# A change to a kernel

A Trainium2 kernel in Tile. Each change is traced through the code before it is run; then its result is given, and at the end why.

## The inputs

From the reference program:

~~~python
D_MODEL = 1024
BATCH = 1
SEQ = 256
DEPTH = 2
EPS = 1e-6
NEG_BIG = -1e30
CONV_A_WIDTH = D_MODEL
CONV_A_K = 3
ATTN_HEADS = 16
HEAD_DIM = 64
ATTN_WIDTH = ATTN_HEADS * HEAD_DIM
ROT_DIM = HEAD_DIM // 4
ROPE_THETA = 500000.0
DILATED_PATTERNS = ((128, 1), (512, 4), (2048, 16))
Q_BLOCK = 128
SSD_EXPAND = 2
SSD_WIDTH = SSD_EXPAND * D_MODEL
SSD_HEAD_DIM = 64
SSD_HEADS = SSD_WIDTH // SSD_HEAD_DIM
SSD_GROUPS = 4
SSD_STATE = 128
SSD_CONV_K = 5
SSD_CHUNK = 128
SSD_CONV_DIM = SSD_WIDTH + 2 * SSD_GROUPS * SSD_STATE
N_BRANCH = 3
D_FF = 4 * D_MODEL
IN_SIZES = (3 * CONV_A_WIDTH, 3 * ATTN_WIDTH, SSD_WIDTH, SSD_CONV_DIM, 2 * SSD_HEADS, N_BRANCH * D_MODEL)
D_IN_PROJ = 3 * CONV_A_WIDTH + 3 * ATTN_WIDTH + SSD_WIDTH + SSD_CONV_DIM + 2 * SSD_HEADS + N_BRANCH * D_MODEL
kernel_name = "hybrid_conv_dilattn_ssd_encoder"
_drawn_inputs = setup_inputs
def setup_inputs(seed: int = 0) -> dict:
    key = jax.random.key(seed)
    ks = jax.random.split(key, 20)
    f32 = jnp.float32
    nrm = lambda k, shape, scale: jax.random.normal(k, shape, f32) * scale
    x = jax.random.normal(ks[0], (BATCH, SEQ, D_MODEL), f32)
    offsets = jax.random.randint(ks[1], (BATCH, 1), 0, 1024, dtype=jnp.int32)
    positions = offsets + jnp.arange(SEQ, dtype=jnp.int32)[None, :]
    dt_init = jnp.exp(jax.random.uniform(ks[9], (DEPTH, 2, SSD_HEADS), f32, math.log(1e-3), math.log(1e-1)))
    return {
        "x": x,
        "positions": positions,
        "mix_norm_w": 1.0 + nrm(ks[2], (DEPTH, D_MODEL), 0.02),
        "w_in": nrm(ks[3], (DEPTH, D_MODEL, D_IN_PROJ), D_MODEL ** -0.5),
        "conv_a_w": nrm(ks[4], (DEPTH, CONV_A_K, CONV_A_WIDTH), CONV_A_K ** -0.5),
        "w_a_out": nrm(ks[5], (DEPTH, CONV_A_WIDTH, D_MODEL), CONV_A_WIDTH ** -0.5),
        "w_b_out": nrm(ks[6], (DEPTH, ATTN_WIDTH, D_MODEL), ATTN_WIDTH ** -0.5),
        "ssd_conv_w": nrm(ks[7], (DEPTH, SSD_CONV_K, SSD_CONV_DIM), SSD_CONV_K ** -0.5),
        "ssd_conv_b": nrm(ks[8], (DEPTH, SSD_CONV_DIM), 0.02),
        "ssd_a_log": jnp.log(jax.random.uniform(ks[10], (DEPTH, 2, SSD_HEADS), f32, 1.0, 16.0)),
        "ssd_dt_bias": dt_init + jnp.log(-jnp.expm1(-dt_init)),
        "ssd_d": 1.0 + nrm(ks[11], (DEPTH, SSD_HEADS), 0.02),
        "ssd_norm_w": 1.0 + nrm(ks[12], (DEPTH, SSD_WIDTH), 0.02),
        "w_c_out": nrm(ks[13], (DEPTH, SSD_WIDTH, D_MODEL), SSD_WIDTH ** -0.5),
        "w_o": nrm(ks[14], (DEPTH, D_MODEL, D_MODEL), D_MODEL ** -0.5),
        "mlp_norm_w": 1.0 + nrm(ks[15], (DEPTH, D_MODEL), 0.02),
        "w_ff1": nrm(ks[16], (DEPTH, D_MODEL, D_FF), D_MODEL ** -0.5),
        "w_ff2": nrm(ks[17], (DEPTH, D_FF, D_MODEL), D_FF ** -0.5),
        "final_norm_w": 1.0 + nrm(ks[18], (D_MODEL,), 0.02),
    }
def setup_inputs(seed=0):
    import zlib
    import numpy as np
    out = dict(_drawn_inputs(seed))
    spreads = {}
    factors = {'ssd_conv_b': 3.032, 'ssd_d': 8.0, 'ssd_norm_w': 4.662, 'final_norm_w': 2.91}
    for name, (base, spread) in spreads.items():
        noise = np.random.default_rng([zlib.crc32(name.encode()), seed]).standard_normal(out[name].shape)
        drawn = base * np.exp(spread * noise) if base else spread * noise
        out[name] = __import__('jax').numpy.asarray(drawn.astype(out[name].dtype))
    for name, factor in factors.items():
        out[name] = (out[name] * factor).astype(out[name].dtype)
    return out
~~~

## The kernel

This version passes the check below.

~~~python
import math
from contextlib import ExitStack
import numpy as np
import concourse.bass as bass
import concourse.tile as tile
from concourse import mybir
from concourse._compat import with_exitstack
F32 = mybir.dt.float32
F32R = mybir.dt.float32r
I32 = mybir.dt.int32
AF = mybir.ActivationFunctionType
ALU = mybir.AluOpType
PSUM = bass.MemoryType.PSUM
P = 128
D = 1024
S = 256
DEPTH = 2
KT = 8
HEADS = 16
FF = 4 * D
EPS = 1e-6
C_MIXW, C_MLPW, C_CONVA, C_SCW, C_SCB, C_SNW, C_SD, C_DTB, C_ALOG, C_SGN = (
    0, 8, 16, 40, 160, 184, 200, 216, 217, 218)
NSMALL = 219
K_ID, K_CNT, K_TRI, K_MSK, K_SEL, K_INVF, K_ROT, K_ROTC, K_RSGN = (
    0, 128, 640, 1152, 1408, 1472, 1473, 1474, 1475)
NCONST = 1476
SWAP = [j + 8 if j < 8 else j - 8 if j < 16 else j for j in range(32)]
TWO_PI = 2.0 * math.pi
PRIO_W = 300
def _bits(v, n):
    m, e = math.frexp(v)
    return math.ldexp(round(m * 2.0**n), e - n)
PI_1 = _bits(TWO_PI, 11)
PI_2 = _bits(TWO_PI - PI_1, 11)
PI_3 = TWO_PI - PI_1 - PI_2
@with_exitstack
def trunk_kernel(ctx: ExitStack, tc: tile.TileContext, xT, pos, wst, wdt, small, fin, consts, out):
    nc = tc.nc
    PE, ACT, DVE, POOL = nc.tensor, nc.scalar, nc.vector, nc.gpsimd
    cpool = ctx.enter_context(tc.tile_pool(name="cpool", bufs=1))
    b8 = ctx.enter_context(tc.tile_pool(name="b8", bufs=10))
    wraw = ctx.enter_context(tc.tile_pool(name="wraw", bufs=5))
    wspl = ctx.enter_context(tc.tile_pool(name="wspl", bufs=3))
    tmp = ctx.enter_context(tc.tile_pool(name="tmp", bufs=1))
    psp = ctx.enter_context(tc.tile_pool(name="psp", bufs=1, space=PSUM))
    x = cpool.tile([P, KT, S], F32, name="x")
    cst = cpool.tile([P, NCONST], F32, name="cst")
    sm = [cpool.tile([P, NSMALL], F32, name=f"sm{l}") for l in range(DEPTH)]
    finw = cpool.tile([P, KT], F32, name="finw")
    posi = cpool.tile([P, S], I32, name="posi")
    nc.scalar.dma_start(sm[0], small[0])
    nc.scalar.dma_start(cst, consts)
    nc.gpsimd.dma_start(posi, pos.to_broadcast([P, S]))
    nc.gpsimd.dma_start(sm[1], small[1])
    nc.gpsimd.dma_start(finw, fin)
    ident = cst[:, K_ID : K_ID + 128]
    cntm = cst[:, K_CNT : K_CNT + 512].rearrange("p (q k) -> p q k", q=2)
    tri = cst[:, K_TRI : K_TRI + 512].rearrange("p (j l) -> p j l", j=4)
    mskL = cst[:, K_MSK : K_MSK + 128]
    mskU = cst[:, K_MSK + 128 : K_MSK + 256]
    ones = cpool.tile([P, 2], F32, name="ones")
    nc.gpsimd.memset(ones, 1.0)
    epsc = cpool.tile([P, 1], F32, name="epsc")
    nc.gpsimd.memset(epsc, EPS)
    sel = cpool.tile([P, 64], F32R, name="sel")
    ACT.copy(sel, cst[:, K_SEL : K_SEL + 64])
    cosT = cpool.tile([P, S], F32, name="cosT")
    sinT = cpool.tile([P, S], F32, name="sinT")
    def bank(tag, bufs):
        return psp.tile([P, 512], F32, name=tag, tag=tag, bufs=bufs)
    class Stream:
        def __init__(self, n_pairs, src):
            self.src, self.n = src, 2 * n_pairs
            self.i = 0
        def _split(self, rawap):
            wh = wspl.tile([P, 1024], F32R, name="wh")
            wl = wspl.tile([P, 1024], F32R, name="wl")
            ACT.copy(wh, rawap)
            DVE.tensor_tensor(wl, rawap, wh.bitcast(F32), ALU.subtract)
            return wh, wl
        def next(self):
            with tc.high_priority(offset=PRIO_W):
                return self._next()
        def _next(self):
            raw = wraw.tile([P, 1024], F32, name="raw")
            nc.sync.dma_start(raw, self.src[self.i // 2][:, (self.i % 2) * 1024 : (self.i % 2) * 1024 + 1024])
            self.i += 1
            return self._split(raw)
    def split_to(dst_h, dst_l, src):
        ACT.copy(dst_h, src)
        DVE.tensor_tensor(dst_l, src, dst_h.bitcast(F32), ALU.subtract)
    def mm3(ps, w, r, kts, first, last):
        wh, wl = (t.rearrange("p (k c) -> p k c", k=8) for t in w)
        rh, rl = r
        n = len(kts)
        for i, kt in enumerate(kts):
            PE.matmul(ps, wh[:, i, :], rh[:, kt, :], start=first and i == 0, stop=False)
            PE.matmul(ps, wh[:, i, :], rl[:, kt, :], start=False, stop=False)
            PE.matmul(ps, wl[:, i, :], rh[:, kt, :], start=False, stop=last and i == n - 1)
    K8 = list(range(8))
    def chunk(st, ps, half, r):
        mm3(ps[:, half * 256 : half * 256 + 256], st.next(), r, K8, True, True)
    class Squares:
        def __init__(self):
            self.acc = None
        def add(self, c):
            sq = tmp.tile([P, 512], F32, name="sq", tag="t2", bufs=5)
            ACT.activation(sq, c, AF.Square)
            if self.acc is None:
                self.acc = tmp.tile([P, 512], F32, name="sqa", bufs=2)
                self.first = sq
                self.n = 1
            elif self.n == 1:
                DVE.tensor_tensor(self.acc, self.first, sq, ALU.add)
                self.n = 2
            else:
                DVE.tensor_tensor(self.acc, self.acc, sq, ALU.add)
        def mean(self, n, sqrt):
            ps = bank("pt", 1)
            for t in range(2):
                for h in range(2):
                    PE.matmul(ps[:, t : t + 1], self.acc[:, h * 256 + t * 128 : h * 256 + t * 128 + 128],
                              ones[:, 0:1], start=h == 0, stop=h == 1)
            ms = tmp.tile([P, 2], F32, name="ms", bufs=2)
            rs = tmp.tile([P, 2], F32, name="rs", bufs=2)
            if sqrt:
                ACT.activation(ms, ps[:, 0:2], AF.Sqrt, bias=epsc, scale=1.0 / n)
            else:
                DVE.tensor_scalar(ms, ps[:, 0:2], 1.0 / n, EPS, ALU.mult, ALU.add)
            DVE.reciprocal(rs, ms)
            return rs
    def scaled_split(dst, kt, wcol):
        h, lo = dst
        ACT.activation(h[:, kt, :], x[:, kt, :], AF.Copy, scale=wcol)
        DVE.scalar_tensor_tensor(lo[:, kt, :], x[:, kt, :], wcol, h[:, kt, :].bitcast(F32),
                                 ALU.mult, ALU.subtract)
    def bcast_tokens(rs, ps):
        for t in range(2):
            PE.matmul(ps[:, t * 128 : t * 128 + 128], rs[:, t : t + 1].to_broadcast([P, P]), ident,
                      start=True, stop=True)
    def rotary_tables():
        pf = tmp.tile([P, S], F32, name="pf", tag="rt0")
        DVE.tensor_copy(pf, posi)
        ang = tmp.tile([P, S], F32, name="ang", tag="rt1")
        DVE.tensor_scalar(ang, pf, cst[:, K_INVF : K_INVF + 1], None, ALU.mult)
        MAG = 1.5 * 2.0**23
        k = tmp.tile([P, S], F32, name="rk", tag="rt2")
        DVE.tensor_scalar(k, ang, 1.0 / TWO_PI, MAG, ALU.mult, ALU.add)
        DVE.tensor_scalar(k, k, MAG, None, ALU.subtract)
        kh = tmp.tile([P, S], F32, name="rkh", tag="rt3")
        MAG2 = MAG * 4096.0
        DVE.tensor_scalar(kh, k, MAG2, None, ALU.add)
        DVE.tensor_scalar(kh, kh, MAG2, None, ALU.subtract)
        kl = tmp.tile([P, S], F32, name="rkl", tag="rt0")
        DVE.tensor_tensor(kl, k, kh, ALU.subtract)
        for kk, c in ((kh, PI_1), (kl, PI_1), (kh, PI_2), (kl, PI_2), (k, PI_3)):
            DVE.scalar_tensor_tensor(ang, kk, -c, ang, ALU.mult, ALU.add)
        lim = 3.1415925
        DVE.tensor_scalar(ang, ang, lim, -lim, ALU.min, ALU.max)
        sn = tmp.tile([P, S], F32, name="sn", tag="rt2")
        ACT.activation(sn, ang, AF.Sin)
        DVE.tensor_scalar(sinT, sn, cst[:, K_RSGN : K_RSGN + 1], None, ALU.mult)
        DVE.scalar_tensor_tensor(ang, ang, -1.0, ang, ALU.mult, ALU.max)
        DVE.tensor_scalar(ang, ang, -1.0, math.pi / 2, ALU.mult, ALU.add)
        cs = tmp.tile([P, S], F32, name="cs", tag="rt3")
        ACT.activation(cs, ang, AF.Sin)
        DVE.tensor_scalar(cosT, cs, cst[:, K_ROT : K_ROT + 1], cst[:, K_ROTC : K_ROTC + 1], ALU.mult, ALU.add)
    def big(name, dt=F32R):
        return b8.tile([P, 8, 256], dt, name=name, tag="b8")
    def layer(l, xw, squares):
        prm = sm[l]
        def col(c, n=1):
            return prm[:, c : c + n]
        st = Stream(108, wst[l])
        bg = []
        def pump(n):
            while n > 0 and bg:
                try:
                    next(bg[0])
                    n -= 1
                except StopIteration:
                    bg.pop(0)
        rs = squares.mean(D, True)
        pn = bank("pt", 1)
        bcast_tokens(rs, pn)
        uh, ul = u = big("uh"), big("ul")
        for kt in range(KT):
            uf = tmp.tile([P, S], F32, name="uf", tag="cacc", bufs=2)
            DVE.scalar_tensor_tensor(uf, x[:, kt, :], col(C_MIXW + kt), pn[:, 0:256], ALU.mult, ALU.mult)
            split_to(uh[:, kt, :], ul[:, kt, :], uf)
        if l == 0:
            rotary_tables()
        v = big("v", F32)
        vv = v.rearrange("p a b -> p (a b)").rearrange("p (t c) -> p t c", t=2)
        for c in range(4):
            ps = bank("mm", 3)
            wA, wB = st.next(), st.next()
            for t in range(2):
                o_ = ps[:, t * 256 : t * 256 + 256]
                for kb, (wh, wl) in enumerate((wA, wB)):
                    whv = wh.rearrange("p (k c) -> p k c", k=4)
                    wlv = wl.rearrange("p (k c) -> p k c", k=4)
                    for k in range(4):
                        kt = 4 * kb + k
                        us = slice(t * 128, t * 128 + 128)
                        PE.matmul(o_, xw[0][:, kt, us], whv[:, k, :], start=kt == 0, stop=False)
                        PE.matmul(o_, xw[0][:, kt, us], wlv[:, k, :], start=False, stop=False)
                        PE.matmul(o_, xw[1][:, kt, us], whv[:, k, :], start=False, stop=kt == 7)
            for t in range(2):
                ACT.activation(vv[:, t, c * 256 : c * 256 + 256], ps[:, t * 256 : t * 256 + 256], AF.Copy,
                               scale=rs[:, t : t + 1])
        bh = big("bh")
        bl = big("bl")
        def attention(c, qk):
            po = None
            for j in range(2):
                rows = slice(j * 64, j * 64 + 64)
                sp = bank("s", 1)
                for t in range(2):
                    PE.matmul(sp[:, t * 256 : t * 256 + 256], qk[rows, 0, t * 128 : t * 128 + 128],
                              qk[rows, 1, :], start=True, stop=True)
                sc = tmp.tile([P, 2, 256], F32, name="sc", bufs=2)
                mx = tmp.tile([P, 2], F32, name="mx", bufs=2)
                den = tmp.tile([P, 2], F32, name="den", bufs=2)
                rden = tmp.tile([P, 2], F32, name="rden", bufs=2)
                for t in range(2):
                    DVE.tensor_tensor_reduce(sc[:, t, :], sp[:, t * 256 : t * 256 + 256], cntm[:, t, :],
                                             1.0, -3.0e38, ALU.add, ALU.max, mx[:, t : t + 1])
                DVE.tensor_scalar(mx, mx, -0.125, None, ALU.mult)
                pr = sc
                for t in range(2):
                    ACT.activation(pr[:, t, :], sc[:, t, :], AF.Exp, bias=mx[:, t : t + 1], scale=0.125,
                                   accum_out=den[:, t : t + 1])
                DVE.reciprocal(rden, den)
                for t in range(2):
                    DVE.tensor_scalar(pr[:, t, :], pr[:, t, :], rden[:, t : t + 1], None, ALU.mult)
                tp_ = bank("pt", 1)
                for kb in range(2):
                    for t in range(2):
                        PE.transpose(tp_[:, kb * 256 + t * 128 : kb * 256 + t * 128 + 128],
                                     pr[:, t, kb * 128 : kb * 128 + 128], ident)
                prt = tmp.tile([P, 512], F32, name="prt", bufs=2)
                ACT.copy(prt, tp_)
                if po is None:
                    po = bank("oy", 1)
                hd = 2 * c + j
                for kb in range(2):
                    PE.matmul(po[rows, 0:256], vv[:, kb, hd * 64 : hd * 64 + 64],
                              prt[:, kb * 256 : kb * 256 + 256], start=kb == 0, stop=kb == 1)
                if j == 0:
                    yield
            ACT.copy(bh[:, c, :], po[:, 0:256])
            DVE.tensor_tensor(bl[:, c, :], po[:, 0:256], bh[:, c, :].bitcast(F32), ALU.subtract)
            yield
        for c in range(8):
            ps = bank("mm", 3)
            for h in range(2):
                chunk(st, ps, h, u)
            psv = ps.rearrange("p (h s) -> p h s", h=2)
            qk = tmp.tile([P, 2, 256], F32, name="qk", bufs=2)
            sw = tmp.tile([P, 2, 256], F32, name="sw", tag="t2", bufs=5)
            cosb = cosT.unsqueeze(1).to_broadcast([P, 2, 256])
            sinb = sinT.unsqueeze(1).to_broadcast([P, 2, 256])
            DVE.tensor_tensor(qk, psv, cosb, ALU.mult)
            DVE.stream_shuffle(sw, psv, SWAP)
            DVE.tensor_tensor(sw, sw, sinb, ALU.mult)
            DVE.tensor_tensor(qk, qk, sw, ALU.add)
            bg.append(attention(c, qk))
            pump(1)
        rdt = wraw.tile([P, 1024], F32, name="raw")
        nc.sync.dma_start(rdt, wdt[l])
        wd = st._split(rdt)
        ps = bank("mm", 3)
        mm3(ps[:, 0:256], wd, u, K8, True, True)
        dtcol = tmp.tile([P, 1], F32, name="dtcol", bufs=2)
        ACT.activation(dtcol, col(C_ALOG), AF.Exp)
        DVE.tensor_tensor(dtcol, dtcol, col(C_SGN), ALU.mult)
        r_ = tmp.tile([P, S], F32, name="dt_r", tag="rt0")
        DVE.tensor_scalar(r_, ps[:, 0:256], col(C_DTB), None, ALU.add)
        ab = tmp.tile([P, S], F32, name="dt_ab", tag="rt1")
        DVE.scalar_tensor_tensor(ab, r_, -1.0, r_, ALU.mult, ALU.max)
        ex = tmp.tile([P, S], F32, name="dt_ex", tag="rt2")
        ACT.activation(ex, ab, AF.Exp, scale=-1.0)
        DVE.tensor_scalar(ab, ex, 2.0, None, ALU.add)
        rc = tmp.tile([P, S], F32, name="dt_rc", tag="rt3")
        DVE.reciprocal(rc, ab)
        z_ = ex
        DVE.tensor_tensor(z_, ex, rc, ALU.mult)
        w_ = tmp.tile([P, S], F32, name="dt_w", tag="rt1")
        DVE.tensor_tensor(w_, z_, z_, ALU.mult)
        pl = tmp.tile([P, S], F32, name="dt_p", tag="rt3")
        DVE.tensor_scalar(pl, w_, 1.0 / 15.0, None, ALU.mult)
        for c in (13.0, 11.0, 9.0, 7.0, 5.0, 3.0):
            DVE.scalar_tensor_tensor(pl, pl, 1.0 / c, w_, ALU.add, ALU.mult)
        DVE.scalar_tensor_tensor(pl, pl, 1.0, z_, ALU.add, ALU.mult)
        DVE.tensor_scalar(r_, r_, 0.0, None, ALU.max)
        DVE.scalar_tensor_tensor(pl, pl, 2.0, r_, ALU.mult, ALU.add)
        DVE.tensor_scalar(pl, pl, dtcol, None, ALU.mult)
        tp = bank("pt", 1)
        for t in range(2):
            PE.transpose(tp[:, t * 128 : t * 128 + 128], pl[:, t * 128 : t * 128 + 128], ident)
        tpv = tp[:, 0:256].rearrange("p (t c) -> p t c", t=2)
        dtt = tmp.tile([P, 2, 128], F32, name="dtt")
        DVE.tensor_scalar(dtt[:, :, 0:64], tpv[:, :, 0:64], 1.18e-38, None, ALU.max)
        DVE.tensor_copy(dtt[:, :, 64:128], tpv[:, :, 64:128])
        lnd = tmp.tile([P, 2, 64], F32, name="lnd")
        ACT.activation(lnd, dtt[:, :, 0:64], AF.Ln)
        pc = bank("pt", 1)
        pcv = pc[:, 0:128].rearrange("p (t c) -> p t c", t=2)
        for t in range(2):
            for d in range(2):
                PE.matmul(pcv[:, t, d * 32 : d * 32 + 32], tri[:, 2 * d + t, :],
                          dtt[:, t, 64 + d * 32 : 96 + d * 32], start=True, stop=True)
        cst2 = tmp.tile([P, 2, 128], F32, name="cum2")
        bs = tmp.tile([P, 2, 64], F32, name="bs")
        DVE.tensor_tensor(bs, lnd, pcv, ALU.subtract)
        chr_ = tmp.tile([P, 2, 64], F32R, name="chr")
        ACT.copy(chr_, pcv)
        DVE.tensor_copy(cst2[:, :, 0:64], chr_.bitcast(F32))
        DVE.tensor_tensor(cst2[:, :, 64:128], pcv, chr_.bitcast(F32), ALU.subtract)
        tp2 = bank("pt", 1)
        for t in range(2):
            PE.transpose(tp2[:, t * 128 : t * 128 + 128], cst2[:, t, :], ident)
        chl = tmp.tile([P, S], F32R, name="chl")
        ACT.copy(chl, tp2[:, 0:256])
        xs = [big(f"xs{i}", F32) for i in range(2)]
        def xsr(ct):
            return xs[ct // 8][:, ct % 8, :]
        def conv5(raw, wct, dst):
            acc = tmp.tile([P, S], F32, name="cacc", bufs=2)
            wc = C_SCW + 5 * wct
            DVE.tensor_scalar(acc, raw, col(wc + 2), col(C_SCB + wct), ALU.mult, ALU.add)
            for j in (0, 1, 3, 4):
                lo, hi = max(0, 2 - j), min(S, S + 2 - j)
                DVE.scalar_tensor_tensor(acc[:, lo:hi], raw[:, lo + j - 2 : hi + j - 2], col(wc + j),
                                         acc[:, lo:hi], ALU.mult, ALU.add)
            ACT.activation(dst, acc, AF.Silu)
        yb = {}
        def ssd_group(g, bc):
            xt = tmp.tile([P, 2, 512], F32, name="xt", bufs=1)
            for t in range(2):
                tx = bank("pt", 1)
                for j in range(4):
                    PE.transpose(tx[:, j * 128 : j * 128 + 128],
                                 xsr(4 * g + j)[:, t * 128 : 128 + t * 128], ident)
                ACT.copy(xt[:, t, :], tx)
            pb = bank("fb", 2)
            for t in range(2):
                PE.matmul(pb[:, t * 256 : t * 256 + 256], bc[:, 0, t * 128 : t * 128 + 128], bc[:, 1, :],
                          start=True, stop=True)
            cb = tmp.tile([P, 512], F32, name="cb", bufs=2)
            ACT.copy(cb, pb)
            yield
            for hp in range(4):
                ct = 4 * g + hp
                py = bank("oy", 1)
                for j in range(2):
                    h = 2 * ct + j
                    fb = bank("fb", 2)
                    PE.matmul(fb[:, 0:256], sel[:, h : h + 1].to_broadcast([P, P]), chl, start=True, stop=True)
                    PE.matmul(fb[:, 256:512], sel[:, 32 + h : 33 + h].to_broadcast([P, P]), chl,
                              start=True, stop=True)
                    lg = tmp.tile([P, 512], F32, name="lg", bufs=2)
                    for t in range(2):
                        sl_ = slice(t * 128, t * 128 + 128)
                        DVE.scalar_tensor_tensor(lg[:, sl_], fb[:, sl_], bs[:, t, h : h + 1], mskL,
                                                 ALU.add, ALU.add)
                        su = slice(256 + t * 128, 384 + t * 128)
                        DVE.scalar_tensor_tensor(lg[:, su], fb[:, su], bs[:, t, 32 + h : 33 + h], mskU,
                                                 ALU.add, ALU.add)
                    a = tmp.tile([P, 512], F32, name="a", bufs=2)
                    ACT.activation(a[:, 128:256], fb[:, 128:256], AF.Exp, bias=bs[:, 0, h : h + 1])
                    ACT.activation(a[:, 256:384], fb[:, 256:384], AF.Exp, bias=bs[:, 1, 32 + h : 33 + h])
                    ACT.activation(lg, lg, AF.Exp)
                    DVE.tensor_tensor(a.rearrange("p (q l) -> p q l", q=4)[:, 0::3, :],
                                      lg[:, 0:256].rearrange("p (q l) -> p q l", q=2),
                                      lg[:, 256:512].rearrange("p (q l) -> p q l", q=2), ALU.add)
                    DVE.tensor_tensor(a, a, cb, ALU.mult)
                    for t in range(2):
                        PE.matmul(py[j * 64 : j * 64 + 64, 0:256],
                                  xt[:, t, hp * 128 + j * 64 : hp * 128 + j * 64 + 64],
                                  a[:, t * 256 : t * 256 + 256], start=t == 0, stop=t == 1)
                    if j == 0:
                        yield
                xv = xsr(ct)
                DVE.scalar_tensor_tensor(xv, xv, col(C_SD + ct), py[:, 0:256], ALU.mult, ALU.add)
                yield
        for g in range(4):
            bc = tmp.tile([P, 2, 256], F32, name="bc", bufs=4)
            for q in range(3):
                ps = bank("mm", 3)
                for h in range(2):
                    chunk(st, ps, h, u)
                    pump(1)
                psv = ps.rearrange("p (h s) -> p h s", h=2)
                if q == 0:
                    ACT.copy(bc, psv)
                    conv5(bc[:, 0, :], 16 + g, bc[:, 0, :])
                    conv5(bc[:, 1, :], 20 + g, bc[:, 1, :])
                else:
                    c0 = 4 * g + 2 * (q - 1)
                    ACT.copy(xs[c0 // 8][:, c0 % 8 : c0 % 8 + 2, :], psv)
                    for h in range(2):
                        conv5(xsr(c0 + h), c0 + h, xsr(c0 + h))
            yb[g] = bc
        bg.extend(ssd_group(g, yb[g]) for g in range(4))
        ah = big("ah")
        al = big("al")
        for c2 in range(4):
            pss = []
            for q in range(3):
                ps = bank("mm", 3)
                for h in range(2):
                    chunk(st, ps, h, u)
                    pump(1)
                psv = ps.rearrange("p (h s) -> p h s", h=2)
                if q == 0:
                    bg_ = tmp.tile([P, 2, 256], F32, name="bga", tag="t2", bufs=5)
                    ACT.copy(bg_, psv)
                elif q == 1:
                    cg = tmp.tile([P, 2, 256], F32, name="cga", tag="t2", bufs=5)
                    ACT.copy(cg, psv)
                else:
                    cx = tmp.tile([P, 2, 256], F32, name="cx", tag="t2", bufs=5)
                    DVE.tensor_tensor(cx, psv, cg, ALU.mult)
                    ca = cg
                    for h in range(2):
                        wc = C_CONVA + 3 * (2 * c2 + h)
                        DVE.tensor_scalar(ca[:, h, :], cx[:, h, :], col(wc + 1), None, ALU.mult)
                        DVE.scalar_tensor_tensor(ca[:, h, 1:S], cx[:, h, 0 : S - 1], col(wc),
                                                 ca[:, h, 1:S], ALU.mult, ALU.add)
                        DVE.scalar_tensor_tensor(ca[:, h, 0 : S - 1], cx[:, h, 1:S], col(wc + 2),
                                                 ca[:, h, 0 : S - 1], ALU.mult, ALU.add)
                    DVE.tensor_tensor(ca, ca, bg_, ALU.mult)
                    split_to(ah[:, 2 * c2 : 2 * c2 + 2, :], al[:, 2 * c2 : 2 * c2 + 2, :], ca)
        mix = big("mix", F32)
        def gate(dst, npump):
            pg = bank("mm", 3)
            for h in range(2):
                chunk(st, pg, h, u)
                pump(npump)
            ACT.activation(dst, pg.rearrange("p (h s) -> p h s", h=2), AF.Tanh, scale=0.5)
        def branch(r, nkb, first, npump, gates=None):
            for c2 in range(4):
                if gates is None:
                    th = tmp.tile([P, 2, 256], F32, name="th", tag="t2", bufs=5)
                    gate(th, npump)
                else:
                    th = gates[:, 2 * c2 : 2 * c2 + 2, :]
                py = bank("mm", 3)
                for h in range(2):
                    o_ = py[:, h * 256 : h * 256 + 256]
                    for kb in range(nkb):
                        mm3(o_, st.next(), r[kb], K8, kb == 0, kb == nkb - 1)
                        pump(npump)
                pyv = py.rearrange("p (h s) -> p h s", h=2)
                m = mix[:, 2 * c2 : 2 * c2 + 2, :]
                if first:
                    DVE.scalar_tensor_tensor(m, th, 1.0, pyv, ALU.add, ALU.mult)
                else:
                    DVE.scalar_tensor_tensor(th, th, 1.0, pyv, ALU.add, ALU.mult)
                    DVE.tensor_tensor(m, m, th, ALU.add)
        branch([(ah, al)], 1, True, 1)
        branch([(bh, bl)], 1, False, 1)
        gc = big("gc", F32)
        for c2 in range(4):
            gate(gc[:, 2 * c2 : 2 * c2 + 2, :], 1)
        pump(1000)
        ch = [big(f"ch{i}") for i in range(2)]
        cl = [big(f"cl{i}") for i in range(2)]
        for g in range(4):
            xg = xs[g // 2][:, (4 * g) % 8 : (4 * g) % 8 + 4, :]
            for q in range(2):
                ps = bank("mm", 3)
                for h in range(2):
                    chunk(st, ps, h, u)
                sz = tmp.tile([P, 2, 256], F32, name="th", tag="t2", bufs=5)
                ACT.activation(sz, ps.rearrange("p (h s) -> p h s", h=2), AF.Silu)
                xq = xg[:, 2 * q : 2 * q + 2, :]
                DVE.tensor_tensor(xq, xq, sz, ALU.mult)
            sq = Squares()
            for q in range(2):
                sq.add(xg[:, 2 * q : 2 * q + 2, :])
            rs = sq.mean(512, True)
            pn = bank("pt", 1)
            bcast_tokens(rs, pn)
            for j in range(4):
                ct = 4 * g + j
                xv = xg[:, j, :]
                DVE.scalar_tensor_tensor(xv, xv, col(C_SNW + ct), pn[:, 0:256], ALU.mult, ALU.mult)
                split_to(ch[ct // 8][:, ct % 8, :], cl[ct // 8][:, ct % 8, :], xv)
        branch([(ch[0], cl[0]), (ch[1], cl[1])], 2, False, 0, gc)
        mh = big("mh")
        ml = big("ml")
        for c2 in range(4):
            m = mix[:, 2 * c2 : 2 * c2 + 2, :]
            hh = mh[:, 2 * c2 : 2 * c2 + 2, :]
            ACT.mul(hh, m, 0.5)
            DVE.scalar_tensor_tensor(ml[:, 2 * c2 : 2 * c2 + 2, :], m, 0.5, hh.bitcast(F32),
                                     ALU.mult, ALU.subtract)
        xm = big("xh"), big("xl")
        sq = Squares()
        for c2 in range(4):
            ps = bank("mm", 3)
            for h in range(2):
                chunk(st, ps, h, (mh, ml))
            xv = x[:, 2 * c2 : 2 * c2 + 2, :]
            DVE.tensor_tensor(xv, xv, ps.rearrange("p (h s) -> p h s", h=2), ALU.add)
            for kt in (2 * c2, 2 * c2 + 1):
                scaled_split(xm, kt, col(C_MLPW + kt))
            sq.add(xv)
        rs = sq.mean(D, False)
        pn = bank("pt", 1)
        bcast_tokens(rs, pn)
        r2 = tmp.tile([P, S], F32, name="r2", tag="rt0")
        ACT.copy(r2, pn[:, 0:256])
        sh = [big(f"sh{i}") for i in range(4)]
        sl = [big(f"sl{i}") for i in range(4)]
        for c2 in range(16):
            ps = bank("mm", 3)
            for h in range(2):
                chunk(st, ps, h, xm)
            r1 = tmp.tile([P, 2, 256], F32, name="th", tag="t2", bufs=5)
            ACT.activation(r1, ps.rearrange("p (h s) -> p h s", h=2), AF.Relu)
            hs = sh[c2 // 4][:, (2 * c2) % 8 : (2 * c2) % 8 + 2, :]
            ls = sl[c2 // 4][:, (2 * c2) % 8 : (2 * c2) % 8 + 2, :]
            ACT.activation(hs, r1, AF.Square)
            DVE.tensor_tensor(r1, r1, r1, ALU.mult)
            DVE.tensor_tensor(ls, r1, hs.bitcast(F32), ALU.subtract)
        r2b = r2.unsqueeze(1).to_broadcast([P, 2, 256])
        nxt = (big("xwh"), big("xwl")) if l + 1 < DEPTH else None
        squares = Squares()
        for c2 in range(4):
            ps = bank("mm", 3)
            for h in range(2):
                for kb in range(4):
                    mm3(ps[:, h * 256 : h * 256 + 256], st.next(), (sh[kb], sl[kb]), K8, kb == 0, kb == 3)
            t2 = tmp.tile([P, 2, 256], F32, name="th", tag="t2", bufs=5)
            DVE.tensor_tensor(t2, ps.rearrange("p (h s) -> p h s", h=2), r2b, ALU.mult)
            xv = x[:, 2 * c2 : 2 * c2 + 2, :]
            DVE.tensor_tensor(xv, xv, t2, ALU.add)
            if nxt:
                for kt in (2 * c2, 2 * c2 + 1):
                    scaled_split(nxt, kt, sm[l + 1][:, C_MIXW + kt : C_MIXW + kt + 1])
            squares.add(xv)
        return nxt, squares
    xw = big("xwh"), big("xwl")
    squares = Squares()
    for c2 in range(4):
        nc.sync.dma_start(x[:, 2 * c2 : 2 * c2 + 2, :], xT[:, 2 * c2 : 2 * c2 + 2, :])
        for kt in (2 * c2, 2 * c2 + 1):
            scaled_split(xw, kt, sm[0][:, C_MIXW + kt : C_MIXW + kt + 1])
        squares.add(x[:, 2 * c2 : 2 * c2 + 2, :])
    for l in range(DEPTH):
        xw, squares = layer(l, xw, squares)
    rs = squares.mean(D, True)
    pn = bank("pt", 1)
    bcast_tokens(rs, pn)
    for kt in range(KT):
        DVE.scalar_tensor_tensor(x[:, kt, :], x[:, kt, :], finw[:, kt : kt + 1], pn[:, 0:256],
                                 ALU.mult, ALU.mult)
        if kt % 2:
            eng = nc.sync if kt % 4 == 1 else nc.scalar
            eng.dma_start(out[:, kt - 1 : kt + 1, :], x[:, kt - 1 : kt + 1, :])
def _blocks(w):
    k, n = w.shape
    return w.reshape(k // 1024, 8, P, n // P, P).transpose(3, 0, 2, 1, 4)
def _weight_stream(w_in, w_a, w_b, w_c, w_o, w1, w2):
    seq = []
    oa, oq, oz, ox, og = 0, 3072, 6144, 8192, 11328
    inb = {o: _blocks(w_in[:, o : o + n])[:, 0] for o, n in
           ((oa, 3072), (oq, 2048), (oz, 2048), (ox, 3072), (og, 3072))}
    wv = w_in[:, oq + 2048 : oq + 3072].reshape(2, 4, P, 4, 256).transpose(3, 0, 2, 1, 4)
    for c in range(4):
        seq += [wv[c, 0], wv[c, 1]]
    for c in range(8):
        seq += [inb[oq][c], inb[oq][8 + c]]
    xb = inb[ox]
    for g in range(4):
        seq += [xb[16 + g], xb[20 + g]] + [xb[4 * g + i] for i in range(4)]
    for c in range(4):
        for q in range(3):
            seq += [inb[oa][8 * q + 2 * c], inb[oa][8 * q + 2 * c + 1]]
    def branch(gi, w):
        wb = _blocks(w)
        for c in range(4):
            if gi < 2:
                seq.extend([inb[og][8 * gi + 2 * c], inb[og][8 * gi + 2 * c + 1]])
            for h in range(2):
                seq.extend(list(wb[2 * c + h]))
    branch(0, w_a)
    branch(1, w_b)
    seq += list(inb[og][16:24])
    seq += list(inb[oz])
    branch(2, w_c)
    for w in (w_o, w1, w2):
        wb = _blocks(w)
        for c in range(wb.shape[0]):
            seq += list(wb[c])
    n = len(seq)
    out = np.empty((n // 2, P, 2, 1024), np.float32)
    for i, b in enumerate(seq):
        out[i // 2, :, i % 2, :] = b.reshape(P, 1024)
    return out.reshape(n // 2, P, 2048)
def _constants():
    c = np.zeros((P, NCONST), np.float32)
    i = np.arange(P)
    c[:, K_ID : K_ID + 128] = np.eye(P)
    q = np.arange(S)[:, None]
    k = np.arange(S)[None, :]
    cnt = (np.abs(q - k) <= 64).astype(np.int64) + (q % 4 == k % 4) + (q % 16 == k % 16)
    lg = np.where(cnt > 0, 8.0 * np.log(np.maximum(cnt, 1)), -1e30).astype(np.float32)
    c[:, K_CNT : K_CNT + 512] = lg.reshape(2, P, S).transpose(1, 0, 2).reshape(P, 512)
    t, l = i[:, None], i[None, :]
    for j, m in enumerate((-(t > l).astype(np.float32), t <= l, t >= l, -(t < l).astype(np.float32))):
        c[:, K_TRI + 128 * j : K_TRI + 128 * j + 128] = m
    c[:, K_MSK : K_MSK + 128] = np.where(l >= t, 0.0, -1e30)
    c[:, K_MSK + 128 : K_MSK + 256] = np.where(l <= t, 0.0, -1e30)
    c[:, K_SEL : K_SEL + 64] = np.concatenate([np.eye(64), np.eye(64)])
    inv = np.array([1.0, 0.1939227432012558, 0.03760603070259094, 0.007292664609849453, 0.0014142135623842478,
                    0.00027424818836152554, 5.3182957344688475e-05, 1.0313385246263351e-05], np.float32)
    d = i % 64
    rot = d < 16
    c[:, K_INVF] = np.where(rot, inv[d % 8], 0.0)
    c[:, K_ROT] = rot
    c[:, K_ROTC] = ~rot
    c[:, K_RSGN] = np.where(d < 8, -1.0, np.where(rot, 1.0, 0.0))
    return c
def _cm(v):
    return np.moveaxis(v.reshape(v.shape[:-1] + (-1, P)), -1, 0)
def kernel(**inputs):
    import concourse.bacc as bacc
    from concourse.bass_utils import run_bass_kernel_spmd
    a = {k: np.asarray(v) for k, v in inputs.items()}
    wst = np.stack([
        _weight_stream(a["w_in"][l], a["w_a_out"][l], a["w_b_out"][l], a["w_c_out"][l], a["w_o"][l],
                       a["w_ff1"][l], a["w_ff2"][l]) for l in range(DEPTH)])
    dtw = a["w_in"][:, :, 11264:11328]
    dtw = np.concatenate([dtw, dtw], axis=2)
    wdt = np.stack([_blocks(dtw[l])[0, 0].reshape(P, 1024) for l in range(DEPTH)])
    small = np.zeros((DEPTH, P, NSMALL), np.float32)
    for l in range(DEPTH):
        s = small[l]
        s[:, C_MIXW : C_MIXW + 8] = _cm(a["mix_norm_w"][l])
        s[:, C_MLPW : C_MLPW + 8] = _cm(a["mlp_norm_w"][l])
        s[:, C_CONVA : C_CONVA + 24] = _cm(a["conv_a_w"][l]).transpose(0, 2, 1).reshape(P, 24)
        s[:, C_SCW : C_SCW + 120] = _cm(a["ssd_conv_w"][l]).transpose(0, 2, 1).reshape(P, 120)
        s[:, C_SCB : C_SCB + 24] = _cm(a["ssd_conv_b"][l])
        s[:, C_SNW : C_SNW + 16] = _cm(a["ssd_norm_w"][l])
        s[:, C_SD : C_SD + 16] = _cm(np.repeat(a["ssd_d"][l], 64))
        s[:, C_DTB] = np.tile(a["ssd_dt_bias"][l].reshape(64), 2)
        s[64:, C_ALOG] = a["ssd_a_log"][l].reshape(64)
        s[:64, C_SGN] = 1.0
        s[64:, C_SGN] = -1.0
    fin = np.ascontiguousarray(_cm(a["final_norm_w"]))
    xT = np.ascontiguousarray(a["x"][0].T.reshape(KT, P, S).transpose(1, 0, 2))
    pos = np.ascontiguousarray(a["positions"].reshape(1, S))
    feeds = [("xT", xT), ("pos", pos), ("wst", wst), ("wdt", wdt), ("small", small), ("fin", fin),
             ("consts", _constants())]
    nc = bacc.Bacc("TRN2", target_bir_lowering=False, num_devices=1)
    arrays, args = {}, []
    for name, arr in feeds:
        arr = np.ascontiguousarray(arr)
        arrays[f"in_{name}_dram"] = arr
        args.append(nc.dram_tensor(f"in_{name}_dram", arr.shape, mybir.dt.from_np(arr.dtype),
                                   kind="ExternalInput").ap())
    args.append(nc.dram_tensor("out_0_dram", (P, KT, S), F32, kind="ExternalOutput").ap())
    with tile.TileContext(nc) as tc:
        trunk_kernel(tc, *args)
    r = run_bass_kernel_spmd(nc, [arrays], core_ids=[0])
    o = np.asarray(r.results[0]["out_0_dram"]).reshape(P, KT, S)
    return np.ascontiguousarray(o.transpose(2, 1, 0).reshape(1, S, D))
~~~

## The check

Each version is built for the chip and then run in the instruction-level simulator with its race detector on. The run must end, and the outputs must be finite and agree with the reference within bounds. A version can fail by a data race, a semaphore race, a deadlock, NaN or inf, wrong values, a read of memory that it has not written, or a refusal by the build. The simulator fills memory that was never written with NaN and refuses most reads of bytes that still belong to an earlier tile. Tile gives a tile its slot at its first write; tiles of one tag take their slots in the order in which the code first writes them, while other ready work may be reordered; a deadlock over slots is found when the kernel is built.

## Change 1, to the kernel above

~~~diff
--- before.py
+++ after.py
@@ -57,14 +57,17 @@
     ident = cst[:, K_ID : K_ID + 128]
     cntm = cst[:, K_CNT : K_CNT + 512].rearrange("p (q k) -> p q k", q=2)
     tri = cst[:, K_TRI : K_TRI + 512].rearrange("p (j l) -> p j l", j=4)
-    mskL = cst[:, K_MSK : K_MSK + 128]
-    mskU = cst[:, K_MSK + 128 : K_MSK + 256]
     ones = cpool.tile([P, 2], F32, name="ones")
     nc.gpsimd.memset(ones, 1.0)
     epsc = cpool.tile([P, 1], F32, name="epsc")
     nc.gpsimd.memset(epsc, EPS)
     sel = cpool.tile([P, 64], F32R, name="sel")
     ACT.copy(sel, cst[:, K_SEL : K_SEL + 64])
+    identr = cpool.tile([P, P], F32R, name="identr")
+    ACT.copy(identr, ident)
+    mskr = cpool.tile([P, 4, P], F32R, name="mskr")
+    for j in range(4):
+        ACT.copy(mskr[:, j, :], cst[:, K_MSK + 128 * (j // 2) : K_MSK + 128 * (j // 2) + 128])
     cosT = cpool.tile([P, S], F32, name="cosT")
     sinT = cpool.tile([P, S], F32, name="sinT")
     def bank(tag, bufs):
@@ -210,64 +213,6 @@
             for t in range(2):
                 ACT.activation(vv[:, t, c * 256 : c * 256 + 256], ps[:, t * 256 : t * 256 + 256], AF.Copy,
                                scale=rs[:, t : t + 1])
-        bh = big("bh")
-        bl = big("bl")
-        def attention(c, qk):
-            po = None
-            for j in range(2):
-                rows = slice(j * 64, j * 64 + 64)
-                sp = bank("s", 1)
-                for t in range(2):
-                    PE.matmul(sp[:, t * 256 : t * 256 + 256], qk[rows, 0, t * 128 : t * 128 + 128],
-                              qk[rows, 1, :], start=True, stop=True)
-                sc = tmp.tile([P, 2, 256], F32, name="sc", bufs=2)
-                mx = tmp.tile([P, 2], F32, name="mx", bufs=2)
-                den = tmp.tile([P, 2], F32, name="den", bufs=2)
-                rden = tmp.tile([P, 2], F32, name="rden", bufs=2)
-                for t in range(2):
-                    DVE.tensor_tensor_reduce(sc[:, t, :], sp[:, t * 256 : t * 256 + 256], cntm[:, t, :],
-                                             1.0, -3.0e38, ALU.add, ALU.max, mx[:, t : t + 1])
-                DVE.tensor_scalar(mx, mx, -0.125, None, ALU.mult)
-                pr = sc
-                for t in range(2):
-                    ACT.activation(pr[:, t, :], sc[:, t, :], AF.Exp, bias=mx[:, t : t + 1], scale=0.125,
-                                   accum_out=den[:, t : t + 1])
-                DVE.reciprocal(rden, den)
-                for t in range(2):
-                    DVE.tensor_scalar(pr[:, t, :], pr[:, t, :], rden[:, t : t + 1], None, ALU.mult)
-                tp_ = bank("pt", 1)
-                for kb in range(2):
-                    for t in range(2):
-                        PE.transpose(tp_[:, kb * 256 + t * 128 : kb * 256 + t * 128 + 128],
-                                     pr[:, t, kb * 128 : kb * 128 + 128], ident)
-                prt = tmp.tile([P, 512], F32, name="prt", bufs=2)
-                ACT.copy(prt, tp_)
-                if po is None:
-                    po = bank("oy", 1)
-                hd = 2 * c + j
-                for kb in range(2):
-                    PE.matmul(po[rows, 0:256], vv[:, kb, hd * 64 : hd * 64 + 64],
-                              prt[:, kb * 256 : kb * 256 + 256], start=kb == 0, stop=kb == 1)
-                if j == 0:
-                    yield
-            ACT.copy(bh[:, c, :], po[:, 0:256])
-            DVE.tensor_tensor(bl[:, c, :], po[:, 0:256], bh[:, c, :].bitcast(F32), ALU.subtract)
-            yield
-        for c in range(8):
-            ps = bank("mm", 3)
-            for h in range(2):
-                chunk(st, ps, h, u)
-            psv = ps.rearrange("p (h s) -> p h s", h=2)
-            qk = tmp.tile([P, 2, 256], F32, name="qk", bufs=2)
-            sw = tmp.tile([P, 2, 256], F32, name="sw", tag="t2", bufs=5)
-            cosb = cosT.unsqueeze(1).to_broadcast([P, 2, 256])
-            sinb = sinT.unsqueeze(1).to_broadcast([P, 2, 256])
-            DVE.tensor_tensor(qk, psv, cosb, ALU.mult)
-            DVE.stream_shuffle(sw, psv, SWAP)
-            DVE.tensor_tensor(sw, sw, sinb, ALU.mult)
-            DVE.tensor_tensor(qk, qk, sw, ALU.add)
-            bg.append(attention(c, qk))
-            pump(1)
         rdt = wraw.tile([P, 1024], F32, name="raw")
         nc.sync.dma_start(rdt, wdt[l])
         wd = st._split(rdt)
@@ -361,18 +306,16 @@
                     PE.matmul(fb[:, 0:256], sel[:, h : h + 1].to_broadcast([P, P]), chl, start=True, stop=True)
                     PE.matmul(fb[:, 256:512], sel[:, 32 + h : 33 + h].to_broadcast([P, P]), chl,
                               start=True, stop=True)
-                    lg = tmp.tile([P, 512], F32, name="lg", bufs=2)
-                    for t in range(2):
-                        sl_ = slice(t * 128, t * 128 + 128)
-                        DVE.scalar_tensor_tensor(lg[:, sl_], fb[:, sl_], bs[:, t, h : h + 1], mskL,
-                                                 ALU.add, ALU.add)
-                        su = slice(256 + t * 128, 384 + t * 128)
-                        DVE.scalar_tensor_tensor(lg[:, su], fb[:, su], bs[:, t, 32 + h : 33 + h], mskU,
-                                                 ALU.add, ALU.add)
                     a = tmp.tile([P, 512], F32, name="a", bufs=2)
                     ACT.activation(a[:, 128:256], fb[:, 128:256], AF.Exp, bias=bs[:, 0, h : h + 1])
                     ACT.activation(a[:, 256:384], fb[:, 256:384], AF.Exp, bias=bs[:, 1, 32 + h : 33 + h])
-                    ACT.activation(lg, lg, AF.Exp)
+                    PE.matmul(fb, identr, mskr.rearrange("p j l -> p (j l)"), start=False, stop=True,
+                              skip_group_check=True)
+                    lg = tmp.tile([P, 512], F32, name="lg", bufs=2)
+                    for d in range(2):
+                        for t in range(2):
+                            q = slice((2 * d + t) * 128, (2 * d + t) * 128 + 128)
+                            ACT.activation(lg[:, q], fb[:, q], AF.Exp, bias=bs[:, t, 32 * d + h : 32 * d + h + 1])
                     DVE.tensor_tensor(a.rearrange("p (q l) -> p q l", q=4)[:, 0::3, :],
                                       lg[:, 0:256].rearrange("p (q l) -> p q l", q=2),
                                       lg[:, 256:512].rearrange("p (q l) -> p q l", q=2), ALU.add)
@@ -392,7 +335,6 @@
                 ps = bank("mm", 3)
                 for h in range(2):
                     chunk(st, ps, h, u)
-                    pump(1)
                 psv = ps.rearrange("p (h s) -> p h s", h=2)
                 if q == 0:
                     ACT.copy(bc, psv)
@@ -404,6 +346,64 @@
                     for h in range(2):
                         conv5(xsr(c0 + h), c0 + h, xsr(c0 + h))
             yb[g] = bc
+        bh = big("bh")
+        bl = big("bl")
+        def attention(c, qk):
+            po = None
+            for j in range(2):
+                rows = slice(j * 64, j * 64 + 64)
+                sp = bank("s", 1)
+                for t in range(2):
+                    PE.matmul(sp[:, t * 256 : t * 256 + 256], qk[rows, 0, t * 128 : t * 128 + 128],
+                              qk[rows, 1, :], start=True, stop=True)
+                sc = tmp.tile([P, 2, 256], F32, name="sc", bufs=2)
+                mx = tmp.tile([P, 2], F32, name="mx", bufs=2)
+                den = tmp.tile([P, 2], F32, name="den", bufs=2)
+                rden = tmp.tile([P, 2], F32, name="rden", bufs=2)
+                for t in range(2):
+                    DVE.tensor_tensor_reduce(sc[:, t, :], sp[:, t * 256 : t * 256 + 256], cntm[:, t, :],
+                                             1.0, -3.0e38, ALU.add, ALU.max, mx[:, t : t + 1])
+                DVE.tensor_scalar(mx, mx, -0.125, None, ALU.mult)
+                pr = sc
+                for t in range(2):
+                    ACT.activation(pr[:, t, :], sc[:, t, :], AF.Exp, bias=mx[:, t : t + 1], scale=0.125,
+                                   accum_out=den[:, t : t + 1])
+                DVE.reciprocal(rden, den)
+                for t in range(2):
+                    DVE.tensor_scalar(pr[:, t, :], pr[:, t, :], rden[:, t : t + 1], None, ALU.mult)
+                tp_ = bank("pt", 1)
+                for kb in range(2):
+                    for t in range(2):
+                        PE.transpose(tp_[:, kb * 256 + t * 128 : kb * 256 + t * 128 + 128],
+                                     pr[:, t, kb * 128 : kb * 128 + 128], ident)
+                prt = tmp.tile([P, 512], F32, name="prt", bufs=2)
+                ACT.copy(prt, tp_)
+                if po is None:
+                    po = bank("oy", 1)
+                hd = 2 * c + j
+                for kb in range(2):
+                    PE.matmul(po[rows, 0:256], vv[:, kb, hd * 64 : hd * 64 + 64],
+                              prt[:, kb * 256 : kb * 256 + 256], start=kb == 0, stop=kb == 1)
+                if j == 0:
+                    yield
+            ACT.copy(bh[:, c, :], po[:, 0:256])
+            DVE.tensor_tensor(bl[:, c, :], po[:, 0:256], bh[:, c, :].bitcast(F32), ALU.subtract)
+            yield
+        for c in range(8):
+            ps = bank("mm", 3)
+            for h in range(2):
+                chunk(st, ps, h, u)
+            psv = ps.rearrange("p (h s) -> p h s", h=2)
+            qk = tmp.tile([P, 2, 256], F32, name="qk", bufs=2)
+            sw = tmp.tile([P, 2, 256], F32, name="sw", tag="t2", bufs=5)
+            cosb = cosT.unsqueeze(1).to_broadcast([P, 2, 256])
+            sinb = sinT.unsqueeze(1).to_broadcast([P, 2, 256])
+            DVE.tensor_tensor(qk, psv, cosb, ALU.mult)
+            DVE.stream_shuffle(sw, psv, SWAP)
+            DVE.tensor_tensor(sw, sw, sinb, ALU.mult)
+            DVE.tensor_tensor(qk, qk, sw, ALU.add)
+            bg.append(attention(c, qk))
+            pump(3)
         bg.extend(ssd_group(g, yb[g]) for g in range(4))
         ah = big("ah")
         al = big("al")
@@ -574,11 +574,11 @@
     wv = w_in[:, oq + 2048 : oq + 3072].reshape(2, 4, P, 4, 256).transpose(3, 0, 2, 1, 4)
     for c in range(4):
         seq += [wv[c, 0], wv[c, 1]]
-    for c in range(8):
-        seq += [inb[oq][c], inb[oq][8 + c]]
     xb = inb[ox]
     for g in range(4):
         seq += [xb[16 + g], xb[20 + g]] + [xb[4 * g + i] for i in range(4)]
+    for c in range(8):
+        seq += [inb[oq][c], inb[oq][8 + c]]
     for c in range(4):
         for q in range(3):
             seq += [inb[oa][8 * q + 2 * c], inb[oa][8 * q + 2 * c + 1]]
~~~

### Trace

1. Hunks in order.
- H1: drops `mskL`, `mskU`; adds `identr` [128,128] F32R and `mskr` [128,4,128] F32R in `cpool`, filled by ACT copies from `cst`.
- H2: removes `bh`, `bl` (tag `b8`), `attention` and the q/k loop from before the dt block.
- H3: in `ssd_group`, the four DVE mask adds become one PE matmul into all 512 columns of `fb` (PSUM tag `fb`, 2 slots) with `start=False`; four ACT Exp then read `fb` into `lg`.
- H4: removes `pump(1)` from the `bc`/`xs` loop.
- H5: puts H2's block back after that loop, with `pump(3)`.
- H6: moves the 16 q/k weight blocks after the 24 `xb` blocks in `_weight_stream`.

2. H1. `mskr[:, j, :]` takes column `K_MSK + 128 * (j // 2)`: j=0,1 read 1152..1279 (old `mskL`), j=2,3 read 1280..1407 (old `mskU`). Flattened this is L, L, U, U, the layout the old `lg` used (`sl_` got `mskL`, `su` got `mskU`). `cst` is written by `nc.scalar.dma_start(cst, consts)` before these copies, and both new tiles are written once, before any layer. The identity holds only 0 and 1. A rounded -1e30 is still a huge negative number, so the mask values survive the F32R copy. `mskL` and `mskU` had no user other than the removed lines.

3. H3, the two matmuls ahead of the new one on PE, group g=0, hp=0, j=0, h=0. `fb` is [128,512] fp32, 2 KiB per partition, one bank.
- `PE.matmul(fb[:, 0:256], sel[:, h : h + 1]..., chl, start=True, stop=True)`: M=128, all four quadrants.
- `PE.matmul(fb[:, 256:512], sel[:, 32 + h : 33 + h]..., chl, start=True, stop=True)`: same bank, same quadrants.

The Trainium skill, "PSUM — Partial Sum Buffer", states that a first matmul clears the written-bits over the whole 2 KiB bank on the quadrants it writes, whichever bytes it writes, and leaves the data. It also states that matmuls start and complete in program order. Bits after the first: 0..255 set, 256..511 clear. After the second: the bank is cleared, then 256..511 are set, so 0..255 are clear with their data intact. The old code only read this data with DVE and ACT, for which the bits do not matter.

4. The new matmul: `PE.matmul(fb, identr, mskr.rearrange("p j l -> p (j l)"), start=False, stop=True, skip_group_check=True)`. Does it add the mask to all four 128-column blocks? The same page says a matmul without the first flag adds where the bit is set and overwrites where it is clear. Between the second matmul and this one the only accesses to `fb` are two ACT reads, which leave bits alone. So:
- columns 256..511: bit set, result is cumulative sum + `mskU`, as intended;
- columns 0..255: bit clear, result is `mskL` alone; the forward cumulative sum from `chl` is overwritten.

No line re-sets the bits of 0..255 in between. The same sequence repeats for h=1, a middle head such as h=17, and the last, h=31, in both layers, since each `fb` begins with the same two `start=True` matmuls.

5. Following the loss. For d=0, `lg[:, q] = Exp(fb[:, q] + bs[:, t, h])` with q = 0:128 (t=0) and 128:256 (t=1). Intended exponent at partition s, column l ≥ s: cum[l] + ln dt[s] − cum[s]. Obtained: ln dt[s] − cum[s], from `DVE.tensor_tensor(bs, lnd, pcv, ALU.subtract)`. The factor exp(cum[l]) is missing on both forward diagonal blocks, which enter `a[:, 0::3, :]` and then `py`. The output cannot match. What remains is whether it stays finite.

6. Size of −cum[s]. `pcv[:, t, 0:32]` uses `tri[:, t, :]` against dt·A, which is negative (`C_SGN` = −1 on rows 64..127 times exp(a_log)).
- t=0: `-(t > l)` gives cum = +Σ|dt·A| over later tokens, so `bs` = ln dt − positive: finite, small.
- t=1: `t <= l` gives cum = −Σ|dt·A| over tokens 0..s of the chunk, so `bs` = ln dt + Σ|dt·A|: positive and growing with s.

For t=1, s=127 the sum covers 128 tokens. A is uniform in 1..16. dt is softplus(projection + bias), the projection about unit variance (normalised input, weights scaled by 1024^-0.5), so the mean dt is near 1.5 times `dt_init` for the larger values. `dt_init` is log-uniform in 0.001..0.1. A head with `dt_init` 0.08 and A 12 gives about 0.12 × 12 × 128 ≈ 180. fp32 exp overflows above about 88.7, which needs `dt_init`·A above about 0.46 after allowing for ln dt ≈ −2 only roughly. With A=16 that is `dt_init` > 0.03, a quarter of the range; averaged over A it is roughly one head in eight. Over 32 forward heads in layer 0 about four are expected to overflow, and as many in layer 1. The mask does not hide it: at s=127, l=127 `mskL` is 0, so `lg[127, 255]` is inf. It is multiplied by `cb`, summed by PE into `py`, and carried through `xv`, the group norm and `mix` to the output as inf or NaN.

7. H3, other hazards. The ACT reads of `fb[:, 128:256]` and `fb[:, 256:384]` precede the new matmul in code and overlap its output, so Tile orders the write after them; `a[:, 128:384]` gets unmasked data as intended. The four later Exp reads follow the matmul through the same tracking. N=512 fits one bank, and both operands are F32R in SBUF. What `skip_group_check` bypasses is not printed; it is taken at its name. The `bs` index for d=1, h=31 is 63:64 of 64 columns.

8. H6 against the order of `st.next()`: 8 v blocks, then 4 × 3 × 2 = 24 `xb` blocks, then 8 × 2 = 16 q/k blocks, then 24 conv-a blocks. The stream lists them in this order. `wdt` comes by its own DMA. The total stays 216.

9. H4, H5, pumping. `bg` is empty during the `xs` loop, so the removed `pump(1)` had nothing to run. `attention` yields twice; `pump(3)` runs both, meets StopIteration, pops it and ends on the empty list. Each `qk` (2 slots) is consumed before the next is written, and `po` (tag `oy`, 1 slot) is read out in the same trip. `ssd_group` has 9 yields per group, 36 in all: 24 pumps in the conv-a loop, the rest inside `branch`, with `pump(1000)` closing before `xs` is gated. All four `bc` tiles fit `bufs=4`.

10. Tag `b8`, 10 slots. During attention the live tiles are `uh`, `ul`, `v`, `xs0`, `xs1`, `bh`, `bl`: 7, as `xwh`/`xwl` were last read in the v loop. `v` is freed after c=7; adding `ah`, `al`, `mix` makes 9, and `gc` comes after `ah`/`al` are consumed. No slot cycle forms. `cpool` grows by 512 + 2048 = 2560 bytes per partition; the total cannot be formed without the slot counts of the unlisted tags and padding. The large pools come to about 80 + 20 + 24 + 16 KiB plus `tmp` near 50 KiB, so a refusal for space is a minor risk.

11. Weighing. The overwrite of `fb[:, 0:256]` by the `start=False` matmul happens on every schedule, and the simulator follows the written-bits. The first visible effect should be an overflow in `lg[:, 128:256]`, giving inf and then NaN. Finite wrong values would need no forward head to pass the overflow bound, which step 6 makes unlikely. A build refusal ranks lower. The forecast is failure by NaN or inf.

Verdict before the run: it produces NaN or inf (chance of passing: 4 in 100).

### Result

The version produced NaN or inf.

~~~text
NonfiniteError: dt.float32@fb_2681_set+128:[[512, 128], [1, 128]]_acted has 1653 nonfinite elements, 10.089111328125%
~~~

## Trying a fix

Steps 4 to 6 found this. `fb` at +128 by 128 columns is the t=1 Exp, and 1653 = 57·58/2 is the `mskL` triangle over partitions 71 to 127. The repair must keep columns 0..255's bits set, so the second `sel` matmul must not clear the bank.

~~~diff
--- before.py
+++ after.py
@@ -306,5 +306,5 @@
                     PE.matmul(fb[:, 0:256], sel[:, h : h + 1].to_broadcast([P, P]), chl, start=True, stop=True)
                     PE.matmul(fb[:, 256:512], sel[:, 32 + h : 33 + h].to_broadcast([P, P]), chl,
-                              start=True, stop=True)
+                              start=False, stop=True, skip_group_check=True)
                     a = tmp.tile([P, 512], F32, name="a", bufs=2)
                     ACT.activation(a[:, 128:256], fb[:, 128:256], AF.Exp, bias=bs[:, 0, h : h + 1])
~~~

The first matmul clears the bank's bits and sets 0..255; the second finds 256..511 clear, overwrites there and sets them. The mask matmul then adds in all four blocks, so exponents stay bounded. The new risk is that the second matmul now relies on following the first on PE, which queue order should give. A second fault hidden by the overflow, in space or tolerance, weighs little. Chance of passing: 88 in 100.

The patched version passed the check.

The pass confirms that the mask now adds in all four blocks, in the simulator; the patched version was not run on a chip. The patch cures the fault and gives up nothing of the change. "so the second `sel` matmul must not clear the bank" is too strong: masking `fb[:, 0:256]` after the read of `fb[:, 128:256]` and before that matmul would also do, untested. Queue order between the two matmuls is relied on, as forecast.

## Why change 1 failed

The Trainium skill, "PSUM — Partial Sum Buffer", gives the deciding rule: a first matmul clears the bits over its 2 KiB bank on the quadrants that it writes, and a later matmul without the flag overwrites where the bit is clear.

The same two `start=True` matmuls stand in the passing kernel, where only DVE and ACT reads followed, and these ignore the bits. By the same page, a chip would overwrite likewise and raise no error (not run).

The trace in hindsight. Step 4 decided it. Steps 5 and 6 followed the loss to the overflow in the block that the message names.

Step 10 is false in "80 + 20 + 24 + 16 KiB plus `tmp` near 50 KiB". `cpool` holds 21780 bytes per partition before padding, about 21 KiB, and the `tmp` tiles add up to about 61 KiB. The slot counts that the step called missing are all printed, since a tag without its own `bufs` takes that of its pool. The sum is about 206 KiB, not 190, so space was tighter than the "minor risk" of step 10 suggests.

The head counts of step 6 are estimates; the message shows only one overflowing block. Step 7 guessed the meaning of `skip_group_check`. The pass of the patched version settles that the build accepts it, that space suffices and that no slot cycle forms. The trace named no second fault, and the run showed none.

To carry over. When a change adds a `start=False` matmul onto a PSUM bank that earlier matmuls filled in column pieces, follow the written-bits: each `start=True` into that bank clears them for the other pieces on the quadrants that it writes, and a later `start=False` matmul onto such a piece overwrites it instead of accumulating.
